# A change to a kernel

A Trainium2 kernel in raw Bass. Each change is traced through the code before it is run; then its result is given, and at the end why.

## The inputs

From the reference program:

~~~python
D_MODEL = 1024
BATCH = 1
SEQ = 512
DEPTH = 2
N_A = DEPTH // 2
N_B = DEPTH - N_A
N_VRES = max(N_A - 1, 0)
HEAD_DIM = 64
N_HEADS = D_MODEL // HEAD_DIM
D_FF = 4 * D_MODEL
DECAY_LORA = 64
AAA_LORA = 64
MV_LORA = 32
GATE_LORA = 160
Q_BLOCK = 128
N_MOD = 6
NORM_EPS = 1e-6
GN_EPS = 64e-5
L2_EPS = 1e-12
CTX_LEN = 256
GRID_W = 64
N_MIXERS = 2
EXPAND = 2
D_INNER = EXPAND * D_MODEL
MLSTM_HEADS = 4
MLSTM_HEAD_DIM = D_INNER // MLSTM_HEADS
CHUNK = 64
CONV_K = 3
FOURIER_GROUPS = 8
FOURIER_GROUP_DIM = D_INNER // FOURIER_GROUPS
N_MLSTM_LAYERS = (DEPTH + 1) // 2
N_FOURIER_LAYERS = DEPTH // 2
LAST_MLSTM = ((DEPTH - 1) // N_MIXERS) * N_MIXERS
EPS = 1e-6
H = MLSTM_HEADS
DH = MLSTM_HEAD_DIM
_drawn_inputs = setup_inputs
def setup_inputs(seed=0):
    out = dict(first_inputs(seed))
    for name, value in second_inputs(seed + 1).items():
        if name != "x":
            out[name + "_2"] = value
    return out
def setup_inputs(seed=0):
    import zlib
    import numpy as np
    out = dict(_drawn_inputs(seed))
    spreads = {}
    factors = {'rw_w1': 8.0,
     'rw_w2': 8.0,
     'rw_kk': 3.925,
     'rw_ka': 3.745,
     'rw_lnw': 4.175,
     'rw_lnb': 6.234,
     'kv_norm_g': 8.0,
     'kv_mod_b': 8.0,
     'kv_kg': 8.0,
     'fx_qg': 8.0,
     'm_conv_b_2': 2.97,
     'm_b_i_2': 8.0}
    for name, (base, spread) in spreads.items():
        noise = np.random.default_rng([zlib.crc32(name.encode()), seed]).standard_normal(out[name].shape)
        drawn = base * np.exp(spread * noise) if base else spread * noise
        out[name] = __import__('jax').numpy.asarray(drawn.astype(out[name].dtype))
    for name, factor in factors.items():
        out[name] = (out[name] * factor).astype(out[name].dtype)
    return out
~~~

## The kernel

This version passes the check below. Parts that the changes do not touch are left out, as marked.

~~~python
from contextlib import ExitStack
import numpy as np
import concourse.bass as bass
from concourse import mybir
F32 = mybir.dt.float32
F32R = mybir.dt.float32r
ACT = mybir.ActivationFunctionType
ALU = mybir.AluOpType
AX = mybir.AxisListType
ds = bass.ds
P = 128
T = 512
# ... lines 13 to 25 left out
NACC = 4
LAGGED = tuple(f"acc_free{b}" for b in range(NACC))
# ... lines 28 to 44 left out
def stream(x):
    def mlp(i):
        up, down = x["mlp_up"][i], x["mlp_down"][i]
# ... lines 48 to 55 left out
    seq = [("split", "wr", blocks(x["rw_wr"][0])),
# ... lines 57 to 63 left out
           ("split", "wo", blocks(x["rw_wo"][0]))]
# ... lines 65 to 101 left out
def vectors(x):
# ... lines 103 to 125 left out
    v["lnw2"], v["skip"] = cols(x["m_ln_w_2"][0]), cols(x["m_skip_2"][0])
# ... lines 127 to 193 left out
        at = 0
# ... lines 195 to 204 left out
class Engine:
    def __init__(self, book, name):
        self.book, self.name, self.latest = book, name, None
        self.made, self.took = {}, {}
    def up(self, sem):
        self.made[sem] = self.made.get(sem, 0) + 1
        self.latest = sem
        return sem, 1
    def up16(self, sem):
        self.made[sem] = self.made.get(sem, 0) + 16
        self.latest = sem
        return sem, 16
    def used(self, sem):
        return sem, self.book.base.get(sem, 0) + self.took[sem]
    def skip(self, sem, k):
        self.took[sem] = self.took.get(sem, 0) + k
    def last(self):
        return self.latest, self.book.base.get(self.latest, 0) + self.made[self.latest]
    def need(self, sem, k=1):
        self.took[sem] = self.took.get(sem, 0) + k
        return sem, self.book.base.get(sem, 0) + self.took[sem]
    def again(self, sem):
        n = self.took.get(sem, 0)
# ... lines 228 to 230 left out
        return [(sem, self.book.base.get(sem, 0) + n)]
    def loop(self, e, n, body):
        made, took, latest = dict(self.made), dict(self.took), self.latest
        body(Dry(), 0)
        dm = {s: v - made.get(s, 0) for s, v in self.made.items()}
        dt = {s: v - took.get(s, 0) for s, v in self.took.items()}
        def at(start, step, i):
            return {s: start.get(s, 0) + (i * step[s] if step[s] else 0) for s in step}
# ... lines 239 to 243 left out
class Signal:
    def __init__(self, label, handle):
        self.label, self.handle, self.base, self.made = label, handle, 0, 0
    def inc(self):
        self.made += 1
        return self.handle, 1
# ... lines 250 to 252 left out
    def at(self, n):
        return self.handle, self.base + n
class Book:
    def __init__(self, nc, ctx):
        self.nc, self.ctx, self.base, self.sems = nc, ctx, {}, {}
        self.spare, self.live, self.named = {}, [], []
        self.engines = [Engine(self, n) for n in ("pe", "act", "dve", "pool", "sp")]
    def sem(self, name):
        if name not in self.sems:
            self.sems[name] = self.ctx.enter_context(self.nc.semaphore(name))
        return self.sems[name]
# ... lines 264 to 273 left out
    def release(self):
        for s in self.live:
            s.base, s.made = s.base + s.made, 0
            self.spare[s.label] = s
        self.live = []
    def phase(self):
        for g in self.engines:
            for s, n in g.made.items():
                self.base[s] = self.base.get(s, 0) + n
            g.made, g.took, g.latest = {}, {}, None
        self.release()
def program(nc, A, out, plan, vat, cat):
    ctx = ExitStack()
    with ctx:
        book = Book(nc, ctx)
        PE, AC, VE, GP, SP = book.engines
        sem = book.sem
        signal = book.flag
        def fixed(name, shape, dt=F32):
            return ctx.enter_context(nc.sbuf_tensor(name, shape, dt))
# ... lines 294 to 316 left out
        def tiles(name, at, n=None, dt=F32, shape=None):
            shape = shape or [P, n, T]
            words = int(np.prod(shape[1:]))
            assert at * T + words <= NT * T, (name, at, words, NT)
            if name not in named:
                named[name] = nc.alloc_sbuf_tensor_at(name, shape, dt, offset=off0 + at * 2048)
            return named[name]
        ps = ctx.enter_context(nc.psum_tensor("ps", [P, 8, 512], F32))
# ... lines 325 to 332 left out
        source, firsts, at = [], {}, {"split": 0, "made": 0}
# ... lines 334 to 380 left out
        def first_block(pool, quarters):
            for n, c in enumerate(quarters):
# ... lines 383 to 385 left out
                pool.tensor_tensor(wlo[:, 0, c], wraw[:, 0, c], whi[:, 0, c].bitcast(F32),
                                   ALU.subtract).then_inc(first_quarter if n < 3 else w_split, 1)
        def split_weights(pool, upto, pieces=1):
            upto = min(upto, n_split)
            while sent["pool"] < upto:
                q = r = sent["pool"]
                n = 1 if q < SPL or q - SPL < turn["done"] else upto - q
                def one(k, i):
# ... lines 394 to 406 left out
                    for c in spans_:
                        o = pool.tensor_tensor(wlo[:, s, c], wraw[:, f, c], whi[:, s, c].bitcast(F32), ALU.subtract)
# ... lines 409 to 424 left out
        acc_free = [sem(f"acc_free{b}") for b in range(NACC)]
        turn = {"acc": 0, "banks": NACC, "begun": 0, "done": 0}
        def block_of(e, q, i, xhi, xlo, nk, width, tokens=((0, T),), k0=0, first=True, final=True, m0=0, mn=None,
# ... lines 428 to 434 left out
            for m in range(width // P if mn is None else mn):
                for a, (t0, nt) in enumerate(tokens):
                    if open_bank is None or first:
                        b = turn["acc"] % turn["banks"]
                        turn["acc"] += 1
                        for w in (bank_free() if bank_free else PE.again(acc_free[b])):
# ... lines 441 to 459 left out
        def block_by_tile(e, q, xhi, xlo, tile_ready, tokens=((0, T),), bank_free=None):
            s = q % SPL
            wh = whi[:, s].rearrange("p (k c) -> p k c", k=KT)
            wl = wlo[:, s].rearrange("p (k c) -> p k c", k=KT)
            if q:
                e.wait_ge(w_split, q + 1)
            accs = []
            for m in range(2):
                for t0, nt in tokens:
                    b = turn["acc"] % turn["banks"]
                    turn["acc"] += 1
                    for w in (bank_free() if bank_free else PE.again(acc_free[b])):
                        e.wait_ge(*w)
                    accs.append((m, t0, nt, b))
            for k in range(KT):
                if q == 0 and k % 2 == 0:
                    e.wait_ge(*((first_quarter, k // 2 + 1) if k < 6 else (w_split, 1)))
                for w in tile_ready(k):
                    e.wait_ge(*w)
                for a, (m, t0, nt, b) in enumerate(accs):
                    mc = slice(m * P, (m + 1) * P)
                    for j, (w, x) in enumerate(((wh, xhi), (wh, xlo), (wl, xhi))):
                        o = e.matmul(ps[:, b, :nt], w[:, k, mc], x[:, k, t0:t0 + nt], start=k == 0 and j == 0,
                                     stop=k == KT - 1 and j == 2)
                        if k == 0 and a == 0 and j == 0:
                            o.then_inc(w_used, 1)
                    if k == KT - 1:
                        o.then_inc(*PE.up(acc_ready))
        def tokens_of(e, q, i, xhi, xlo, nk=8, width=256):
# ... lines 489 to 492 left out
            for t in range(T // P):
                b = turn["acc"] % turn["banks"]
                turn["acc"] += 1
                for w in PE.again(acc_free[b]):
# ... lines 497 to 505 left out
        def phase_start():
            book.phase()
# ... lines 508 to 510 left out
            turn["banks"] = NACC
# ... lines 512 to 517 left out
        hh, hl = tiles("hh", 8, KT, F32R), tiles("hl", 16, KT, F32R)
# ... lines 519 to 530 left out
        def root(e, rooted, at=7):
# ... lines 532 to 541 left out
        def norm_of_x(gain, shift, fresh=True):
            rooted, inverted, spread = signal("rooted"), signal("inverted"), signal("root_spread")
            scaled, rounded, parted = signal("x_scaled"), signal("x_rounded"), signal("x_parted")
# ... lines 545 to 547 left out
            def on_act(e, beside=None):
# ... lines 549 to 552 left out
                for k in range(KT):
                    e.wait_ge(*scaled.at(k + 1))
                    e.activation(hh[:, k], ps[:, 4 + k % 3], ACT.Identity, bias=shift(k)).then_inc(*rounded.inc())
            def on_dve(e):
# ... lines 557 to 559 left out
                for k in range(KT + 1):
# ... lines 561 to 565 left out
                    if k:
                        e.wait_ge(*rounded.at(k))
                        e.scalar_tensor_tensor(hl[:, k - 1], ps[:, 4 + (k - 1) % 3], shift(k - 1),
                                               hh[:, k - 1].bitcast(F32), ALU.add, ALU.subtract).then_inc(*parted.inc())
# ... lines 570 to 706 left out
        w_sb, a_sb, r_sb, k_sb, v_sb = (arena[:, 33 + 8 * j:41 + 8 * j] for j in range(5))
# ... lines 708 to 712 left out
        with nc.Block() as block:
# ... lines 714 to 730 left out
            def read_done(n):
                s = acc_free[n % 3]
                return s, book.base.get(s, 0) + n // 3 + 1
# ... lines 734 to 743 left out
            def _(pe):
                def full(name, n, width, j, after=lambda i: None):
                    buf, first = mix_to[j], KT * MIX_ORDER.index(j)
                    for i in range(n):
                        if i == 0 and width == 256:
                            block_by_tile(pe, firsts[name][1], buf[0], buf[1], lambda k: [mix_ready.at(first + k + 1)])
# ... lines 750 to 793 left out
            def _(dve):
# ... lines 795 to 804 left out
                def mix_low(n):
                    j, k = mixes[n]
                    dve.wait_ge(*mix_high.at(n + 1))
                    dve.tensor_tensor(mix_to[j][1][:, k], ps[:, 5 + n % 2], mix_to[j][0][:, k].bitcast(F32),
                                      ALU.subtract).then_inc(*mix_ready.inc())
# ... lines 810 to 818 left out
                def hidden_low(n, x, lo, hi):
                    dve.wait_ge(*hid_high.at(n + 1))
                    dve.tensor_tensor(lo, x, hi.bitcast(F32), ALU.subtract).then_inc(*hid_ready.inc())
# ... lines 822 to 837 left out
                def decay(g):
                    kx, ax, rx = k_sb[:, g], a_sb[:, g], r_sb[:, g]
# ... lines 840 to 894 left out
            def _(act):
# ... lines 896 to 916 left out
                def read_out(dst, func, bias=0.0, rows=slice(0, P)):
                    b = bank()
                    act.wait_ge(*AC.need(acc_ready))
                    act.activation(dst, ps[rows, b], func, bias=bias).then_inc(*AC.up(acc_free[b]))
# ... lines 921 to 956 left out
                for k in range(KT):
                    high(2)
                    read_out(r_sb[:, k], ACT.Copy)
# ... lines 960 to 1044 left out
        order += corrected_units(6) + corrected_units(7)
        order += part_units("EP", 4, 5, 6, 7) + part_units("GA", 2, 3) + part_units("YC", 2, 3)
        for c in range(1, 7):
            order += h_units(1, c)
            order += y_units(2 * c - 2, 2 * c - 1) if c <= 2 else []
        order += y_units(4, 5) + s_units(0, 1) + y_units(6, 7) + s_units(2, 3, 4, 5, 6, 7)
        nth, unit_bank, counts = {}, {}, {"a": 0, "v": 0}
        for i, (name, reader) in enumerate(order):
            counts[reader] += 1
            nth[name] = (reader, counts[reader])
            unit_bank[name] = i % 7
        before = {name: order[i - 7][0] for i, (name, _) in enumerate(order) if i >= 7}
        for p in (5, 6, 7):
            before["SP", p] = "SP", p - 3
            unit_bank["SP", p] = unit_bank["SP", p - 3]
        def linear(e, name, xhi, xlo, part=(0, None), nk=8, width=256, **kw):
            n = [c for _, m, c in plan if m == name][0]
            lo, hi = part[0], part[1] or n
            q = firsts[name][1] + lo
            if hi - lo <= 2:
                for j in range(hi - lo):
                    block_of(e, q + j, 0, xhi, xlo, nk, width, **kw)
                return
            def two(f, i):
                for j in range(2):
                    block_of(f, q + j, 2 * i, xhi, xlo, nk, width, **kw)
            PE.loop(e, (hi - lo) // 2, two)
        def one_of(buf, i):
            return buf[:, ds(i, 1)].rearrange("p a t -> p (a t)")
        def add_to_x(e, gate, n=KT):
            def four(f, i):
                for j in range(4):
                    b = bank()
                    f.wait_ge(*VE.need(acc_ready))
                    xt = one_of(x_sb, 4 * i + j)
                    f.scalar_tensor_tensor(xt, ps[:, b], gate(4 * i + j), xt, ALU.mult,
                                           ALU.add).then_inc(*VE.up(acc_free[b]))
            VE.loop(e, n // 4, four)
        def add_to_x_once(e, gate, squared, added, spare):
            for m in range(KT):
                b = bank()
                e.wait_ge(*VE.need(acc_ready))
                e.scalar_tensor_tensor(x_sb[:, m], ps[:, b], gate(m), x_sb[:, m], ALU.mult,
                                       ALU.add).then_inc(*VE.up(acc_free[b]))
                add_square(e, m, squared, added, spare)
        sq_total, sq_last = sq[:, 3], sq[:, 1]
        def sqrt_table(e):
            e.activation(started[:, 0:1], C("zero"), ACT.Sqrt)
        def square_at(k, spare):
            if k in (0, KT - 1):
                return sq_total if k == 0 else sq_last
            return ps[:, spare]
        def squares_of_x(e, squared, added, spare, beside=None):
            for k in range(KT):
                if k == KT - 1:
                    sqrt_table(e)
                e.wait_ge(*AC.need(acc_free[k % NACC]))
                if 2 <= k < KT - 1:
                    e.wait_ge(*added.at(k - 1))
                    if beside is not None:
                        e.wait_ge(*beside.at(k))
                e.activation(square_at(k, spare), x_sb[:, k], ACT.Square).then_inc(*squared.inc())
        def add_square(e, k, squared, added, spare):
            if not 0 < k < KT - 1:
                return
            e.wait_ge(*squared.at(k + 1))
            if k > 1:
                e.wait_ge(*added.at(k - 1))
            e.tensor_tensor(sq_total, sq_total, ps[:, spare], ALU.add).then_inc(*added.inc())
        def sum_of(e, src, at, first, last):
            for t in range(4):
                o = e.matmul(ps[:, 7, at + t:at + t + 1], src[:, P * t:P * t + P], ones[:, 0:1], start=first and t == 0,
                             stop=last, skip_group_check=True)
            return o
        def summed_blocks(e, block, squared, added, summed, beside=None):
            for j in range(4):
                block(j)
            if beside is not None:
                beside()
            e.wait_ge(*added.at(KT - 2))
# ... lines 1125 to 1131 stand in the diff
            by_act, by_dve = signal("unit_by_act"), signal("unit_by_dve")
            tb_ready = signal("bonus_part")
            vb_out, vb_in = [signal(f"bonus_out{d}") for d in range(4)], signal("bonus_in")
            blk_out, blk_in = signal("blocks_out"), signal("blocks_in")
            inverted, inv_out, inv_in = signal("blocks_inverted"), signal("inverse_out"), signal("inverse_in")
            y_squared, y_summed = signal("y_squared"), signal("y_summed")
# ... lines 1138 to 1144 stand in the diff
            cond_in, cond_used = [signal(f"cond_in{n}") for n in range(8)], signal("cond_used")
            row, row_at = tiles("mod_row", 26, shape=[P, D]), ps[:, 4:6].rearrange("p b t -> p (b t)")
            cond_w = [tiles(f"mod_w{n}", at, shape=[P, 2, D]) for n, at in enumerate((57, 65, 36, 40, 44, 32, 61, 69))]
            def load_cond(e, n):
                if n >= 8:
                    e.wait_ge(*cond_used.at(n - 7))
                e.dma_start(cond_w[n % 8][:].rearrange("p m k -> p (m k)"),
                            A["wcond"][MOD0 + 8 + n]).then_inc(*cond_in[n % 8].dma())
            def project_sync(sp):
                sp.wait_ge(*by_dve.at(nth["H", 1, 6, 1][1]))
                load_cond(sp, 1)
                sp.wait_ge(*by_dve.at(nth["Y", 7][1]))
                for n in (2, 3, 4):
                    load_cond(sp, n)
                sp.wait_ge(*by_dve.at(nth["SP", 3][1]))
                sp.dma_start(row[:], A["crow"][0]).then_inc(*row_in.dma())
                sp.wait_ge(*by_dve.at(nth["SP", 7][1]))
                for n in (5, 6, 7):
                    load_cond(sp, n)
                load_weights(sp, ahead(*names)[0])
            def project_pool(pool):
                split_weights(pool, ahead(*names)[1])
            def gate_tile(pe, n):
                pe.wait_ge(*by_dve.at(nth["SP" if n < 2 else "Y", n if n < 2 else 4 + n][1]))
                block_of(pe, firsts["g2"][1], 0, sgh, sgl, 2, D, m0=n, mn=1, tell=n == 0)
            def project_tensor(pe):
                block_of(pe, firsts["g2"][1], 0, sgh, sgl, 2, D, m0=4, mn=4, tell=False)
                pe.wait_ge(*by_dve.at(nth["SP", 7][1]))
                qk_product(pe, 7, 6)
                def wo_block(j):
# ... lines 1175 to 1181 stand in the diff
                    pe.wait_ge(*cond_used.at(12))
                    qk_product(pe, 8, 5)
# ... lines 1184 to 1191 stand in the diff
                        act.activation(row_at, row[:], ACT.Silu).then_inc(*row_ready.inc())
                qk_read_out(act, 7, 6)
                act.dma_start(x_sb[:], A["xT"]).then_inc(*AC.up16(sem("x_again")))
                fold_read_out(act, 7, 6)
                for n in range(8, 12):
                    load_cond(act, n)
                squares_of_x(act, squared, added, 6)
                qk_read_out(act, 8, 5)
            def project_vector(dve, finish):
                chain = sem("dve")
                def cond_block(n):
                    if n == 0:
                        dve.wait_ge(*row_ready.at(1))
                    dve.wait_ge(*cond_in[n % 8].at(16 * (n // 8 + 1)))
                    for m in range(2):
                        c = 16 + 2 * n + m
                        o = dve.scalar_tensor_tensor(cond_w[n % 8][:, m], cond_w[n % 8][:, m], 1.0, row_at, ALU.mult,
                                                     ALU.mult, accum_out=mod[0][:, c:c + 1])
                    o.then_inc(*cond_used.inc())
# ... lines 1211 to 1227 stand in the diff
                gate = mod[0][:, 16:24]
                dve.scalar_tensor_tensor(gate, gate, 1.0, V("modb0", 16, 8), ALU.add, ALU.add).then_inc(*VE.up(chain))
                dve.wait_ge(*VE.last())
                dve.wait_ge(*VE.need(sem("x_again"), 16))
                for m in range(KT):
                    b = bank()
                    dve.wait_ge(*VE.need(acc_ready))
                    dve.scalar_tensor_tensor(x_sb[:, m], ps[:, b], mod[0][:, 16 + m:17 + m], x_sb[:, m], ALU.mult,
                                             ALU.add).then_inc(*VE.up(acc_free[b]))
                    if m < 4:
                        cond_block(4 + 2 * m)
                        cond_block(5 + 2 * m)
                    add_square(dve, m, squared, added, 6)
                    if m == 4:
                        dve.wait_ge(*cond_used.at(12))
                        dve.tensor_tensor(mod[0][:, 24:40], mod[0][:, 24:40], V("modb0", 24, 16), ALU.add).then_inc(*VE.up(chain))
                        dve.wait_ge(*VE.last())
                        gains(dve, 1, V("nmlp0"), mod[0][:, 32:40])
            def rows(c2):
                return slice(64 * c2, 64 * c2 + 64)
            @block.sync
            def _(sp):
                def bonus_out(d):
                    sp.wait_ge(*by_dve.at(nth["BS", 2 * d + 1][1]))
                    sp.dma_start(d_vb[:, 2 * d:2 * d + 2], arena[:, 65 + 2 * d:67 + 2 * d]).then_inc(*vb_out[d].dma())
                def blocks_out(hf):
                    sp.wait_ge(*by_dve.at(nth["GB", 4 * hf + 3, 1][1]))
                    src = arena[:, A_t(4 * hf):A_t(4 * hf) + 4].rearrange("p a (i t) -> p (a i) t", t=CH)
                    for q in range(4):
                        dst = d_blk[hf, 32 * q:32 * q + 32].rearrange("i (s t) -> s i t", t=32)
                        sp.dma_start(dst, src[32 * q:32 * q + 32, :, 32 * (q % 2):32 * (q % 2) + 32]).then_inc(*blk_out.dma())
                def blocks_in(hf):
                    sp.wait_ge(*blk_out.at(64 * (hf + 1)))
                    sp.dma_start(tt.rearrange("p s t -> p (s t)"), d_blk[hf]).then_inc(*blk_in.dma())
                def inverse_back(hf):
                    sp.wait_ge(*inverted.at(hf + 1))
                    sp.dma_start(d_inv[hf], tt.rearrange("p s t -> p (s t)")).then_inc(*inv_out.dma())
                    sp.dma_start(d_turn[hf], tn.rearrange("p s t -> p (s t)")).then_inc(*inv_out.dma())
                    sp.wait_ge(*inv_out.at(32 * (hf + 1)))
                    if hf == 0:
                        blocks_in(1)
                    dst = arena[:, A_t(4 * hf):A_t(4 * hf) + 4].rearrange("p a (i t) -> p (a i) t", t=CH)
                    for q in range(4):
                        src = d_inv[hf, 32 * q:32 * q + 32].rearrange("i (s t) -> s i t", t=32)
                        sp.dma_start(dst[32 * q:32 * q + 32, :, 32 * (q % 2):32 * (q % 2) + 32], src).then_inc(*inv_in.dma())
                    for q in (0, 2):
                        src = d_turn[hf, 32 * q:32 * q + 32].rearrange("i (s t) -> s i t", t=32)
                        sp.dma_start(t11[hf][32 * q:32 * q + 32].rearrange("p (i t) -> p i t", t=32),
                                     src).then_inc(*inv_in.dma())
                blocks_out(0)
                blocks_in(0)
                bonus_out(0)
                bonus_out(1)
                blocks_out(1)
                inverse_back(0)
                bonus_out(2)
                bonus_out(3)
                inverse_back(1)
                sp.wait_ge(*by_dve.at(nth["H", 0, 6, 1][1]))
                for d in range(4):
                    sp.wait_ge(*vb_out[d].at(16))
                sp.dma_start(arena[:, 25:33], d_vb).then_inc(*vb_in.dma())
                sp.wait_ge(*by_dve.at(nth["YC", 3, 1][1]))
                load_cond(sp, 0)
                load_weights(sp, ahead(*rwkv_inputs)[0] + 1)
                project_sync(sp)
            @block.gpsimd
            def _(pool):
                def stepped(o):
                    o.then_inc(*inverse_step.inc())
                    pool.wait_ge(*inverse_step.at(inverse_step.made))
                for hf in HALVES:
                    pool.wait_ge(*blk_in.at(16 * (hf + 1)))
                    for s in range(1, 31):
                        n = 31 - s
                        part = tmp[:, :s * n].rearrange("p (i j) -> p i j", j=n)
                        row = tt[:, s:s + 1, s + 1:].broadcast_to([P, s, n])
                        col = tt[:, 0:s, s:s + 1].broadcast_to([P, s, n])
                        stepped(pool.tensor_tensor(part, row, col, ALU.mult))
                        stepped(pool.tensor_tensor(tt[:, 0:s, s + 1:], tt[:, 0:s, s + 1:], part, ALU.add))
# ... lines 1308 to 1622 left out
            def _(dve):
# ... lines 1624 to 1631 left out
                def bonus_part(p):
                    if p >= 2:
                        dve.wait_ge(*to_dve.at(nth["BS", p - 2][1]))
                    dve.scalar_tensor_tensor(tb[p % 2], r_sb[:, p], V("pair", 5 * p + 2), k_sb[:, p], ALU.mult,
# ... lines 1636 to 1704 left out
                def finish(*pairs):
# ... lines 1706 to 1711 left out
                    for p in pairs:
                        dve.wait_ge(*y_scaled.at(p + 1))
                        taken(dve.scalar_tensor_tensor(r_sb[:, p], ps[:, unit_bank["SP", p]], V("pair", 5 * p + 4),
# ... lines 1715 to 1758 left out
        def mlp_phase(layer, gain_no, context=False):
# ... lines 1760 to 1762 left out
            with nc.Block() as block:
# ... lines 1764 to 1839 left out
                def _(pe):
# ... lines 1841 to 1844 left out
                    for name, (what, q) in zip(names, order):
                        if name == names[0]:
                            q0 = firsts[name][1]
                            block_by_tile(pe, q0, hh, hl, normed)
                            pe.wait_ge(qk_read, unit + 2)
                            block_of(pe, q0 + 1, 0, hh, hl, KT, 256)
                            linear(pe, name, hh, hl, part=(2, 4))
                        elif what == "up":
                            linear(pe, name, hh, hl)
# ... lines 1854 to 1874 left out
                def _(act):
                    def up_tile(n):
                        b = bank()
                        act.wait_ge(*AC.need(acc_ready))
                        act.activation(relu[:, n % 4], ps[:, b], ACT.Relu).then_inc(*AC.up(acc_free[b]))
                        act.wait_ge(*AC.need(acc_free[b]))
# ... lines 1881 to 1885 left out
                    def down_tile():
                        b = bank()
                        AC.skip(acc_ready, 1)
                        AC.skip(acc_free[b], 1)
# ... lines 1890 to 1920 left out
                def _(dve):
                    def up_tile(n):
                        bank()
                        VE.skip(acc_ready, 1)
                        dve.wait_ge(*mid_high.at(n + 1))
                        dve.tensor_tensor(midl[n // KT % 2][:, n % KT], rsq[:, n % 4],
                                          midh[n // KT % 2][:, n % KT].bitcast(F32), ALU.subtract).then_inc(*mid_low.inc())
                    def down_tile(m):
                        b = bank()
                        dve.wait_ge(*VE.need(acc_ready))
                        dve.scalar_tensor_tensor(x_sb[:, m], ps[:, b], mod[layer][:, 40 + m:41 + m], x_sb[:, m], ALU.mult,
                                                 ALU.add).then_inc(*VE.up(acc_free[b]))
# ... lines 1933 to 1980 left out
        with nc.Block() as block:
# ... lines 1982 to 1990 left out
            def _(pe):
# ... lines 1992 to 1994 left out
                block_by_tile(pe, q0, hh, hl, normed)
                pe.wait_ge(qk_read, 11)
                block_of(pe, q0 + 1, 0, hh, hl, KT, 256)
                linear(pe, "kvk", hh, hl, part=(2, 4))
                block_of(pe, firsts["kvf"][1], 0, hh, hl, KT, P)
                fold_product(pe, 10, 4)
                for j in range(4):
                    tokens_of(pe, firsts["kvv"][1] + j, 0, hh, hl)
            @block.scalar
            def _(act):
                norm_act(act)
                qk_read_out(act, 10, 2)
                for k in range(KT):
                    b = bank()
                    act.wait_ge(*AC.need(acc_ready))
                    act.activation(kk_sb[:, k], ps[:, b], ACT.Copy).then_inc(*AC.up(acc_free[b]))
                b = bank()
                act.wait_ge(*AC.need(acc_ready))
                act.activation(f16[:, 0], ps[:16, b], ACT.Identity, bias=V("fb")[:16]).then_inc(*AC.up(acc_free[b]))
# ... lines 2014 to 2021 left out
            def _(dve):
                norm_dve(dve)
                VE.skip(acc_ready, KT + 1)
# ... lines 2025 to 2029 left out
                dve.tensor_tensor(f16[:, 2], f16[:, 2], f16[:, 1], ALU.subtract).then_inc(*VE.up(chain))
# ... lines 2031 to 2035 left out
                for j in range(4):
                    for t in range(4):
                        b = bank()
                        dve.wait_ge(*VE.need(acc_ready))
                        dve.tensor_copy(vtok[:, t, 256 * j:256 * j + 256],
                                        ps[:, b, :256]).then_inc(*VE.up(acc_free[b]))
# ... lines 2042 to 2055 left out
        with nc.Block() as block:
# ... lines 2057 to 2068 left out
            gated, weighted, rounded, parted = signal("o_gated"), signal("o_weighted"), signal("o_rounded"), signal("o_parted")
# ... lines 2070 to 2084 left out
            def _(pe):
                made = [0]
                def bank_free():
                    made[0] += 1
                    n = made[0] - NACC
# ... lines 2090 to 2097 left out
                def scale(i, j):
                    if i >= 2:
                        pe.wait_ge(*(gated if j else weighted).at(i - 1))
# ... lines 2101 to 2151 left out
                block_by_tile(pe, q0, hh, hl, normed, bank_free=bank_free)
                pe.wait_ge(qk_read, 12)
                for j in range(1, 8):
                    block_of(pe, q0 + j, 0, hh, hl, KT, 256, bank_free=bank_free)
# ... lines 2156 to 2178 left out
                def fo_block(j):
                    if j:
                        block_of(pe, firsts["fo"][1] + j, 0, oh, ol, KT, 256)
                    else:
                        block_by_tile(pe, firsts["fo"][1], oh, ol, lambda k: [raised.at(NI), parted.at(k + 1)])
                summed_blocks(pe, fo_block, x_squared, x_added, x_summed, beside=lambda: qk_product(pe, 12, 4))
            @block.scalar
            def _(act):
                def read_q(k):
                    act.wait_ge(*AC.need(acc_ready))
                    act.activation(q_sb[:, k], ps[:, k % NACC], ACT.Copy).then_inc(*q_read.inc())
# ... lines 2190 to 2193 left out
                def read_g(k):
                    act.wait_ge(*AC.need(acc_ready))
                    act.activation(g_sb[:, k], ps[:, k % NACC], ACT.Sigmoid).then_inc(*g_read.inc())
# ... lines 2197 to 2219 left out
                def round_of(i):
                    act.wait_ge(*weighted.at(i + 1))
                    act.activation(oh[:, i], otile[:], ACT.Copy).then_inc(*rounded.inc())
# ... lines 2223 to 2258 left out
            def _(dve):
# ... lines 2260 to 2284 left out
                def gate(i):
# ... lines 2286 to 2290 left out
                    dve.tensor_tensor(otile[:], ps[:, VALUES], g_sb[:, i], ALU.mult).then_inc(*gated.inc())
                def weigh(i):
                    dve.wait_ge(*spread.at(i + 1))
                    dve.wait_ge(*gated.at(i + 1))
                    dve.tensor_tensor(otile[:], otile[:], ps[:, SPREAD], ALU.mult).then_inc(*weighted.inc())
                def part(i):
                    dve.wait_ge(*rounded.at(i + 1))
                    dve.tensor_tensor(ol[:, i], otile[:], oh[:, i].bitcast(F32), ALU.subtract).then_inc(*parted.inc())
                norm_dve(dve)
                dve.tensor_scalar(qgs[:], V("qg", 0), 0.125, None, ALU.mult)
                for k in range(KT):
# ... lines 2302 to 2304 left out
                    if k == 1:
                        dve.wait_ge(*f_high.at(1))
                        dve.tensor_tensor(f_split[LOW, 0], fneg[:], f_split[:16, 0].bitcast(F32), ALU.subtract)
# ... lines 2308 to 2350 left out
        rowt = fixed("rowt", [P, NACC])
# ... lines 2352 to 2362 left out
        for h in range(HM):
            for m in range(4):
                if h + 1 < HM:
                    order += [("xm", h + 1, 2 * m), ("xm", h + 1, 2 * m + 1)]
                    order += [("v", h, n) for n in V_BEHIND.get(m, ())]
# ... lines 2368 to 2376 left out
        with nc.Block() as block:
            names = [f"{n}{h}" for n in ("xm", "qk") for h in range(HM)]
            acc_taken = sem("acc_taken")
            def taken(what, h, n):
                if (what, h, n) in low_place:
                    return low_made.at(low_place[what, h, n] + 1)
                if (what, h) == ("v", HM - 1):
                    return last_value_taken.at(n + 1)
                return acc_taken, book.base.get(acc_taken, 0) + read_place[what, h, n] + 1
# ... lines 2386 to 2389 left out
            scaled, rounded, parted = signal("h_scaled"), signal("h_rounded"), signal("h_parted")
            v_summed = signal("v_summed")
            high_made, low_made = signal("high_part_made"), signal("low_part_made")
# ... lines 2393 to 2405 left out
            def xc_high(h, m):
                return sem("xc_high"), book.base.get(sem("xc_high"), 0) + 4 * h + m + 1
            def gates_read_by(n):
                return sem("gates_read"), book.base.get(sem("gates_read"), 0) + n
# ... lines 2410 to 2418 left out
            def _(pool):
                def low(h, m):
                    pool.wait_ge(*xc_high(h, m))
                    pool.tensor_tensor(xcl[:, m], xcs[m], xch[:, m].bitcast(F32),
                                       ALU.subtract).then_inc(*GP.up(sem("xc_ready")))
# ... lines 2424 to 2433 left out
            def _(pe):
                made = [0]
                def bank_free():
                    made[0] += 1
                    return [taken(*order[made[0] - 1 - NACC])] if made[0] > NACC else []
# ... lines 2439 to 2449 left out
                def xm_of(h):
                    for m in range(4):
                        block_of(pe, firsts[f"xm{h}"][1] + m // 2, 0, h2h, h2l, KT, 256, tokens=spans, m0=m % 2, mn=1,
                                 tell=m % 2 == 0, bank_free=bank_free)
                        for n in V_BEHIND.get(m, ()):
# ... lines 2455 to 2543 left out
            def _(act):
# ... lines 2545 to 2577 left out
                def round_h(n):
                    src, gain, norm, shift, k, part, width = h_of(n)
                    act.wait_ge(*scaled.at(n + 1))
                    act.activation(h2h[:, k, part], ps[:, 4 + n % 2, :width], ACT.Identity, bias=shift).then_inc(*rounded.inc())
# ... lines 2582 to 2602 left out
                for h in range(HM):
# ... lines 2604 to 2622 left out
                    for i, s in enumerate(score_order(h)):
                        read_out(ssb[:, s], T, scale=KS)
                        if h == HM - 2:
                            AC.skip(acc_ready, 1)
# ... lines 2627 to 2643 left out
            def _(dve):
# ... lines 2645 to 2650 left out
                def part_h(n):
                    src, gain, norm, shift, k, part, width = h_of(n)
                    dve.wait_ge(*rounded.at(n + 1))
                    dve.scalar_tensor_tensor(h2l[:, k, part], ps[:, 4 + n % 2, :width], shift, h2h[:, k, part].bitcast(F32),
                                             ALU.add, ALU.subtract).then_inc(*parted.inc())
# ... lines 2656 to 2679 left out
                def conv(h, m, beside=None):
# ... lines 2681 to 2685 left out
                    if 4 * h + m:
                        dve.wait_ge(sem("conv_done"), book.base.get(sem("conv_done"), 0) + 4 * h + m)
# ... lines 2688 to 2705 left out
                    if h:
                        dve.wait_ge(sem("xc_ready"), book.base.get(sem("xc_ready"), 0) + 4 * (h - 1) + m + 1)
                    dve.tensor_copy(xcs[m], y).then_inc(*VE.up(sem("conv_done")))
                def value_sum(h, s):
                    n = place["v", h, s]
                    dve.wait_ge(acc_ready, book.base.get(acc_ready, 0) + n + 1)
                    dve.wait_ge(*taken("v", h - 1, s))
                    dve.tensor_reduce(vsum[:, s:s + 1], ps[:, n % NACC], AX.X, ALU.add, negate=True).then_inc(*v_summed.inc())
                def value_read(h, s):
                    dve.wait_ge(*v_summed.at(6 * h + s + 1))
                    dve.wait_ge(sem("v_sent"), book.base.get(sem("v_sent"), 0) + 16 * h)
                    dve.tensor_scalar(vsb[:, s], ps[:, place["v", h, s] % NACC], 512.0, vsum[:, s:s + 1], ALU.mult,
                                      ALU.add).then_inc(*last_value_taken.inc())
                def last_lows(j, part):
                    for m in range(4):
                        dve.wait_ge(*xc_high(HM - 1 + j, m))
                        dve.tensor_tensor(xcl[:, m, part], xcs[m][:, part], xch[:, m, part].bitcast(F32),
                                          ALU.subtract).then_inc(*last_low[j].inc())
                def low(h, m):
                    dve.wait_ge(*xc_high(h, m))
                    dve.tensor_tensor(xcl[:, m], xcs[m], xch[:, m].bitcast(F32),
                                      ALU.subtract).then_inc(*VE.up(sem("xc_ready")))
                def low_of(what, h, n):
# ... lines 2729 to 2733 left out
                    dve.tensor_tensor(lo, ps[:, place[what, h, n] % NACC].rearrange("p (k c) -> p k c", c=P), hi.bitcast(F32),
                                      ALU.subtract).then_inc(*low_made.inc())
                for m in range(4):
                    conv(0, m)
                for h in range(HM):
# ... lines 2739 to 2741 left out
                    if h + 1 < HM:
# ... lines 2743 to 2747 left out
                        else:
                            conv(1, 2, lambda tap: low_of("q", 0, {2: 0, 6: 1}.get(tap, 4)))
# ... lines 2750 to 2791 left out
        def gated(e, func):
            for j in range(4):
                b = bank()
                e.wait_ge(*AC.need(acc_ready))
                e.activation(gt_[:, j], ps[:, b], func).then_inc(*AC.up(acc_free[b]))
# ... lines 2797 to 2816 left out
        with nc.Block() as block:
# ... lines 2818 to 2825 left out
            def all_sent(what):
                return sem(what), book.base[sem(what)]
# ... lines 2828 to 2862 left out
            def _(pe):
# ... lines 2864 to 2912 left out
                def o_bank():
                    made[0] += 1
                    return [o_read.at(made[0] - NACC)] if made[0] > NACC else []
# ... lines 2916 to 2938 left out
                for i in range(HM):
# ... lines 2940 to 2944 left out
                    for s in range(6):
                        values(0, s, s + 1)
                        if i and more and s == 1:
                            pe.wait_ge(sem("spread_taken"), book.base.get(sem("spread_taken"), 0) + 2 * (i + 2))
# ... lines 2949 to 2982 left out
            def _(act):
# ... lines 2984 to 3045 left out
                act.wait_ge(sem("spread_taken"), book.base.get(sem("spread_taken"), 0) + 2)
# ... lines 3047 to 3096 left out
                for i in range(4):
                    if i == 0:
                        gated(act, ACT.Silu)
# ... lines 3100 to 3107 left out
                    if i:
                        gated(act, ACT.Silu)
                    for j in range(4):
                        act.wait_ge(*AC.need(sem(f"gated{j}")))
# ... lines 3112 to 3116 left out
                for b in range(NACC):
                    AC.skip(acc_free[b], 4)
# ... lines 3119 to 3121 left out
            def _(dve):
# ... lines 3123 to 3182 left out
                step(dve.tensor_tensor(gl[:], gacc[:], gl[:], ALU.subtract))
# ... lines 3184 to 3188 left out
                step(dve.tensor_tensor(gdir[:], li[:], bcum[:], ALU.subtract))
# ... lines 3190 to 3213 left out
                for i in range(4):
# ... lines 3215 to 3219 left out
                    for j in range(4):
                        n = 4 * i + j
                        dve.wait_ge(*o_applied.at(n + 1))
                        dve.scalar_tensor_tensor(ps[:, 4 + j], skip_sb[:, n], V("skip", n), ps[:, 4 + j], ALU.mult,
                                                 ALU.add).then_inc(*y_made.inc())
                    for j in range(4):
                        n = 4 * i + j
                        dve.wait_ge(*VE.need(acc_free[j]))
                        dve.wait_ge(*y_made.at(n + 1))
                        dve.tensor_tensor(ps[:, 4 + j], ps[:, 4 + j], gt_[:, j], ALU.mult).then_inc(*VE.up(sem(f"gated{j}")))
                    for j in range(4):
                        n = 4 * i + j
                        dve.wait_ge(*VE.need(sem("y_high")))
                        dve.tensor_tensor(yl[:, n], ps[:, 4 + j], yh[:, n].bitcast(F32), ALU.subtract).then_inc(*y_low.inc())
                VE.skip(acc_ready, 2 * ET)
# ... lines 3235 to 3247 left out
        with nc.Block() as block:
# ... lines 3249 to 3271 left out
            def _(pe):
                made = [0]
                def bank_free():
                    made[0] += 1
                    return [u_read.at(made[0] - NACC)] if made[0] > NACC else []
                def project(g):
                    if g == 0:
                        block_by_tile(pe, firsts["fu"][1], hh, hl, normed, bank_free=bank_free)
                        return
                    block_of(pe, firsts["fu"][1] + g, 0, hh, hl, KT, 256, bank_free=bank_free)
# ... lines 3282 to 3329 left out
                linear(pe, "fz", hh, hl)
                wide_out(pe, "fo2", y_low, squared, added, summed)
            @block.scalar
            def _(act):
                def project(g):
                    for k in range(2):
# ... lines 3336 to 3338 left out
                        act.activation(u_late[:, 2 * (g % 2) + k, :2 * P - 1], ps[:, (2 * g + k) % NACC, HC:],
# ... lines 3340 to 3374 left out
                for i in range(4):
                    for j in range(4):
# ... lines 3377 to 3380 left out
                        act.activation(ps[:, 4 + j], ps[:, j], ACT.Silu).then_inc(*AC.up(acc_free[j]))
# ... lines 3382 to 3385 left out
                for b in range(NACC):
                    AC.skip(acc_free[b], 4)
# ... lines 3388 to 3390 left out
            def _(dve):
                def fold(g):
                    for k in range(2):
                        u, b = u_sb[:, 2 * (g % 2) + k], (2 * g + k) % NACC
# ... lines 3395 to 3400 left out
                        dve.tensor_tensor(u[:, HC:], ps[:, b, 1:2 * P], late, ALU.subtract).then_inc(*u_read.inc())
# ... lines 3402 to 3404 left out
                def positions(g):
                    dve.wait_ge(*sin_read.at(g + 1))
                    dve.wait_ge(*cos_done.at(g + 1))
                    for m, op in enumerate((ALU.add, ALU.subtract)):
# ... lines 3409 to 3422 left out
                for i in range(4):
                    for j in range(4):
                        n = 4 * i + j
                        dve.wait_ge(*VE.need(acc_free[j]))
                        dve.tensor_tensor(ps[:, 4 + j], y_sb[:, n], ps[:, 4 + j], ALU.mult).then_inc(*y_gated.inc())
                    for j in range(4):
                        n = 4 * i + j
                        dve.wait_ge(*y_high.at(n + 1))
                        dve.tensor_tensor(yl[:, n], ps[:, 4 + j], yh[:, n].bitcast(F32), ALU.subtract).then_inc(*y_low.inc())
                VE.skip(acc_ready, 2 * ET)
# ... lines 3433 to 3469 left out
~~~

## The check

Each version is built for the chip and then run in the instruction-level simulator with its race detector on. The run must end, and the outputs must be finite and agree with the reference within bounds. A version can fail by a data race, a semaphore race, a deadlock, NaN or inf, wrong values, a read of memory that it has not written, or a refusal by the build. The simulator fills memory that was never written with NaN and refuses most reads of bytes that still belong to an earlier tile. The race detector takes semaphore waits and drains, with what follows from them, as order. Queue order serves between TensorE's matmuls and transposes, except in the row-tile case below; on another engine it does not order a compute instruction's write after an earlier compute instruction's read, whatever the distance. It also counts as data races, when nothing orders them, two engines on one PSUM bank and 32-partition quadrant, reads included; two matmuls from different row tiles of one tiling mode into one bank and quadrant; and two Pool instructions in which different Q7 cores both read or both write the same 16 partitions, the cores being counted from each operand's start partition. A wait on an engine's compute instruction covers its earlier compute instructions. Most reads of SBUF or PSUM bytes last written under another tensor's name are refused, padding included.

## Change 1, to the kernel above

~~~diff
--- before.py
+++ after.py
@@ -1125,7 +1125,6 @@
             sum_of(e, sq_total, 0, True, False)
             e.wait_ge(*squared.at(KT))
             sum_of(e, sq_last, 0, False, True).then_inc(*summed.inc())
-        yg = tiles("yg", 24, 2)
         phase_start()
         with nc.Block() as block:
             to_act, to_dve = signal("unit_for_act"), signal("unit_for_dve")
@@ -1138,7 +1137,10 @@
             y_rooted, y_inverted = signal("y_rooted"), signal("y_inverted")
             y_cleared, y_paired, y_scaled = signal("y_rows_cleared"), signal("y_pair_made"), signal("y_scaled")
             own_step, inverse_step = signal("own_step"), signal("inverse_step")
-            x_made = signal("x_ready")
+            gated = signal("gated")
+            def low_made(k):
+                s = acc_free[k % NACC]
+                return s, book.base.get(s, 0) + k // NACC + 1
             names = ("g2", "wo")
             squared, added, summed = signal("x_squared"), signal("square_added"), signal("square_summed")
             row_in, row_ready = signal("cond_row_in"), signal("cond_row_ready")
@@ -1175,7 +1177,7 @@
                     if j:
                         block_of(pe, firsts["wo"][1] + j, 0, hh, hl, KT, 256)
                     else:
-                        block_by_tile(pe, firsts["wo"][1], hh, hl, lambda k: [x_made.at(k + 1)])
+                        block_by_tile(pe, firsts["wo"][1], hh, hl, lambda k: [low_made(k)])
                     if j == 0:
                         fold_product(pe, 7, 6)
                 def eighth_unit():
@@ -1184,8 +1186,9 @@
                 summed_blocks(pe, wo_block, squared, added, summed, beside=eighth_unit)
             def project_scalar(act):
                 for k in range(KT):
-                    act.wait_ge(*AC.need(acc_free[k % NACC]))
-                    act.activation(hh[:, k], yg[:, k % 2], ACT.Copy).then_inc(*AC.up(sem("rounded")))
+                    act.wait_ge(*gated.at(k + 1))
+                    AC.skip(acc_free[k % NACC], 1)
+                    act.activation(hh[:, k], ps[:, k % NACC], ACT.Copy).then_inc(*AC.up(sem("rounded")))
                     if k == 5:
                         act.wait_ge(*row_in.at(16))
                         act.wait_ge(*by_dve.at(nth["SP", 7][1]))
@@ -1211,17 +1214,15 @@
                 for k in range(KT + 1):
                     if k < KT:
                         b = bank()
-                        if k >= 2:
-                            dve.wait_ge(*x_made.at(k - 1))
                         dve.wait_ge(*VE.need(acc_ready))
                         dve.wait_ge(*by_dve.at(nth["SP", k][1]))
-                        dve.tensor_tensor(yg[:, k % 2], ps[:, b], r_sb[:, k], ALU.mult).then_inc(*VE.up(acc_free[b]))
+                        dve.tensor_tensor(ps[:, b], ps[:, b], r_sb[:, k], ALU.mult).then_inc(*gated.inc())
                         if k < 4:
                             finish(k + 4)
                     if k:
                         dve.wait_ge(*VE.need(sem("rounded")))
-                        dve.tensor_tensor(hl[:, k - 1], yg[:, (k - 1) % 2], hh[:, k - 1].bitcast(F32),
-                                          ALU.subtract).then_inc(*x_made.inc())
+                        dve.tensor_tensor(hl[:, k - 1], ps[:, (k - 1) % NACC], hh[:, k - 1].bitcast(F32),
+                                          ALU.subtract).then_inc(*VE.up(acc_free[(k - 1) % NACC]))
                 for n in range(4):
                     cond_block(n)
                 dve.wait_ge(*cond_used.at(4))
~~~

### Trace

1. The diff, hunk by hunk.
 - Hunk 1 removes the SBUF tile `yg` (arena slots 24 and 25).
 - Hunk 2 drops the signal `x_made`, adds the signal `gated`, and adds `low_made(k)`, a wait on `acc_free[k % NACC]` at base + k//4 + 1.
 - Hunk 3 makes the first `wo` block wait on `low_made(k)`.
 - Hunk 4: ACT waits on `gated.at(k + 1)`, skips one `acc_free` count, and reads `ps[:, k % NACC]` into `hh[:, k]`.
 - Hunk 5: DVE forms the product in place in `ps[:, b]` and increments `gated`. Its low part reads PSUM and `hh`, writes `hl[:, k-1]` and increments `acc_free[(k-1) % NACC]`. The wait on `x_made` is removed.

2. Removed tile and names. `yg` held the gated product, and both its printed readers (the ACT copy and the DVE subtract) now read PSUM. `mod_row` is at 26 and is not moved. `gated` and `low_made` are bound again later in `program`, as `def gated(e, func)`, as `gated, weighted, ... = signal(...)` and as `high_made, low_made = signal(...)`. Those bindings come in later phases, after this block has closed, and their users are traced after them. The label "gated" differs from the semaphores `gated0` to `gated3` and from "o_gated". The semaphore count does not grow beyond one for one. Nothing clashes.

3. Does bank k % 4 really hold gate tile k? `gate_tile(n)` issues m = 0..3, and `project_tensor` then issues m0=4, mn=4. `gate_tile` waits explicitly for SP 0, SP 1, Y 6 and Y 7. The tail order Y 4, 5, SP 0, 1, Y 6, 7, SP 2... matches banks 0, 1, 2, 3 for those four and 4, 5, 6 for SP 2, 3, 4, with SP 5, 6, 7 moved onto 4, 5, 6. The acc banks are therefore 0..3 in turn. The explicit waits stand where `PE.again` has nothing to wait for, so `acc_free` has no earlier use in this phase. The former ACT line also waited on `acc_free[k % NACC]` for a product that DVE signalled on `acc_free[b]`. Tile k is in bank k % 4 and the first count is base + 1.

4. Counts on `acc_free`. Lows 0..3 give each bank base + 1 and lows 4..7 give base + 2. `low_made(0)` is bank 0 at +1, `low_made(3)` is bank 3 at +1, `low_made(4)` is bank 0 at +2, and `low_made(7)` is bank 3 at +2. DVE makes all of these increments, and so does `add_to_x` style reading in the `wo` loop, which gives +3 and +4. ACT skips two per bank, so `squares_of_x` needs +3 for k=0..3 and +4 for k=4..7, which are the `wo` additions. One engine in order makes every increment, so no wait can be met by a different one. No semaphore race is found here.

5. PSUM ownership on the first trip. PE finishes tile 0 in bank 0 with `acc_ready`. DVE waits for it and for SP 0, then writes the product in bank 0 and increments `gated` to 1. ACT waits for 1, reads bank 0 into `hh[:, 0]` and increments `rounded`. DVE takes tile 1 in bank 1, then waits for `rounded` 1, reads bank 0 and increments `acc_free[0]` to +1. In bank 0 the two DVE accesses are ordered through ACT, and ACT's read ends before DVE's low begins. While ACT reads bank k % 4, DVE's product work is in bank (k+1) % 4, and `finish` reads banks 4, 5, 6. No two engines meet in a bank.

6. Middle trip, k = 4. PE may write tile 4 into bank 0 only at `acc_free[0]` = +1, which low 0 gives. That also covers ACT's read of bank 0, since low 0 waited for `rounded`. DVE's product 4 writes bank 0 after its own earlier low 0 read; queue order does not serve there. The chain low 0, `acc_free`, PE, `acc_ready`, DVE orders them. The removed wait `x_made.at(k - 1)` protected only the two slots of `yg`.

7. Last trips and the start of `wo`. The first `wo` block takes banks 0 and 1, where `PE.again` asks for two releases, that is lows 4 and 5. Its first matmul overwrites bank 0 after low 4 has read it. The second block takes banks 2 and 3 after lows 6 and 7. For each k it reads `hh[:, k]` and `hl[:, k]` after `low_made(k)`. Low k waited for `rounded`, so the wait covers both buffers. For k = 0..3 a level of +1 is enough, because lows 0..3 made it.

8. Could the later release close a cycle? Tile 4 now waits for low 0, and low 0 comes after product 1 and `finish(5)`. `finish(5)` needs the PE unit SP 5, whose bank waits for SP 2. `project_tensor` waits for SP 7 straight after its g2 block without issuing a unit in between, so SP 5..7 stand before that block on PE. `finish(4)` follows product 0, and SP 7, which waits for SP 4, can proceed. Then tile 5 needs low 1 (after `finish(6)`), and tile 6 needs low 2 (after `finish(7)`). Tile 7 needs low 3, which follows product 4 and so tile 4, already released by low 0. The arrows run one way.

9. ACT's side of the same question. `hh[:, k]` for k = 0..5 waits only for `gated`. At k = 5 ACT waits for `row_in` and SP 7. `row_in` needs SP 3 and the SP queue, and SP 7 comes from `finish(7)` at DVE's k = 3. Neither needs `rounded` 6. The row activation writes banks 4 and 5 after SP 7, as before. ACT's position relative to products 0..3 is unchanged.

10. Operand rules. The product has one PSUM input, `ps[:, b]`, with `r_sb` in SBUF, and an fp32 output to PSUM. The low part has one PSUM input and `hh` in SBUF. The Trainium skill's page "PSUM — Partial Sum Buffer" allows at most one PSUM tensor input to VectorE and requires 4-byte writes to PSUM; both hold. All tiles start at partition 0. The in-place product reads and writes the same element positions.

11. Values and write protection. The product is the same fp32 number formerly put in `yg`, so hi and lo split alike. DVE writes do not touch the written bits, and the later `wo` group begins with `start=True` in each bank. Writes to `hh` and `hl` follow the same product-complete condition as before.

12. Weighing. The riskiest new access is DVE's low read of bank k % 4 against PE's next matmul there. It is closed by `.then_inc(*VE.up(acc_free[(k - 1) % NACC]))` together with `PE.again(acc_free[b])`. The left-out lines that place the SP units on PE bear on the hang question, and the printed wait for SP 7 settles it. The forecast is a pass.

Verdict before the run: it passes the check (chance of passing: 90 in 100).

### Result

The version passed the check.

## Why change 1 passed

A near version failed with a data race:

~~~text
RaceCondition: Single-core race (core 0)
READ(x_54) without proper synchronization with prior op WRITE(x_54) that updates x_again to 16, but this READ only waited on x_again >= 0. The prior op is SDMA packets on HWDGE queue of Activation (qActDynamicHW) engines 0,1,2,3,4,5,6,7,8,9,10,11,12,13,14,15 (#20 on engine 0).
Prior Instruction I-5124 : ACT DMACopy out=[dt.float32@x_54_set:[[4096, 128], [1, 4096]]] in=[dt.float32@xT_set:[[4096, 128], [1, 4096]]] queue=qActDynamicHW mode=Copy oob_is_err=True cce_op=AluOpType.bypass single_packet=False ant_dge_precooked=True  update:S[x_again]+=16
[cut]
~~~

From that version to this one:

~~~diff
--- before.py
+++ after.py
@@ -1188,4 +1188,5 @@
                 for k in range(KT):
                     act.wait_ge(*gated.at(k + 1))
+                    AC.skip(acc_free[k % NACC], 1)
                     act.activation(hh[:, k], ps[:, k % NACC], ACT.Copy).then_inc(*AC.up(sem("rounded")))
                     if k == 5:
~~~

The change could most easily have broken in ACT's count of `acc_free`. The old loop consumed one release per gate tile with `AC.need(acc_free[k % NACC])`, two per bank. The new loop waits on `gated`, yet DVE still releases each bank twice, now after the low part, through `VE.up(acc_free[(k - 1) % NACC])`. `AC.skip(acc_free[k % NACC], 1)` keeps ACT's count at two. In `squares_of_x` the waits are then base + 3 for k = 0..3 and base + 4 for k = 4..7, the levels made by DVE's `wo` additions into `x_sb`.

Those additions come after `dve.wait_ge(*VE.need(sem("x_again"), 16))`, so ACT's reads of `x_sb` are ordered behind its own reload DMA as well, although ACT never waits on `x_again`.

The near version lacks only the skip. By the code's arithmetic its waits fall to base + 1 and base + 2, which the gate lows already meet. The message reports a READ of `x_54` that waited on `x_again >= 0` after the ACT DMACopy from `xT`. The reader is cut off; it is likely the `ACT.Square` activation. The deciding rule is the check's: a wait on an increment of a DVE compute instruction covers DVE's earlier waits and writes, while issuing the DMA on ACT's own queue does not order ACT's later reads of `x_sb` behind it.

The trace in hindsight. The forecast was right. Step 4 decided it: with "ACT skips two per bank", the square waits land on +3 and +4, the `wo` additions. It did not follow those counts to `x_sb` and `x_again`, the pair that the near version's run exposes, and step 12 ranked the PE overwrite as riskier. Step 3's bank positions and its claim of no earlier `acc_free` use, and step 8's place for SP 5 to 7 on PE, rest partly on left-out lines. The pass shows no race in bank reuse and no deadlock from the later release in the simulator; on a chip this is not run.

To carry over. When a wait built with `need` is replaced by a wait on another signal, recount every later `need` of the old semaphore on that engine, and check which write and which DMA completion each level still covers.
